# A change to a kernel

A Trainium2 kernel in raw Bass. Each change is traced through the code before it is run; then its result is given, and at the end why.

## The inputs

From the reference program:

~~~python
D_MODEL = 2048
BATCH = 1
SEQ = 256
DEPTH = 1
MIX_WIDTH = D_MODEL
DIFF_WIDTH = MIX_WIDTH // 2
MLA_WIDTH = MIX_WIDTH - DIFF_WIDTH
DH_DIFF = 64
DV_DIFF = 2 * DH_DIFF
H_DIFF = DIFF_WIDTH // DV_DIFF
QK_NOPE = 128
QK_ROPE = 64
QK_HEAD = QK_NOPE + QK_ROPE
V_MLA = 128
H_MLA = MLA_WIDTH // V_MLA
Q_LORA = 512
KV_LORA = 256
ROPE_THETA = 10000.0
D_FF = ((8 * D_MODEL + 3 * 256 - 1) // (3 * 256)) * 256
REL_BUCKETS = 32
REL_MAX_DIST = 128
Q_BLOCK = 128
EPS = 1e-6
Q_DIFF_COLS = H_DIFF * 2 * DH_DIFF
K_DIFF_COLS = H_DIFF * 2 * DH_DIFF
V_DIFF_COLS = H_DIFF * DV_DIFF
IN_COLS = Q_DIFF_COLS + K_DIFF_COLS + V_DIFF_COLS + Q_LORA + KV_LORA + QK_ROPE
CONV_WIDTH = D_MODEL // 2
CONV_K = 3
HEAD_DIM = 128
ATTN_WIDTH = D_MODEL // 2
N_HEADS = ATTN_WIDTH // HEAD_DIM
D_FF_2 = 4 * D_MODEL
BLOCK_Q = 128
SPLIT_SIZES = (CONV_WIDTH, CONV_WIDTH, CONV_WIDTH,
               ATTN_WIDTH, ATTN_WIDTH, ATTN_WIDTH,
               N_HEADS, D_MODEL, D_MODEL)
def setup_inputs(seed=0):
    out = dict(first_inputs(seed))
    for name, value in second_inputs(seed + 1).items():
        if name != "x":
            out[name + "_2"] = value
    return out
def setup_inputs(seed=0):
    import zlib
    import numpy as np
    out = dict(_drawn_inputs(seed))
    spreads = {}
    factors = {'g_norm1': 8.0,
     'g_q_diff': 8.0,
     'g_k_diff': 8.0,
     'lambda_vecs': 8.0,
     'g_subln': 8.0,
     'g_q_a': 8.0,
     'g_kv_a': 8.0,
     'g_q_mla': 8.0,
     'g_k_mla': 8.0,
     'g_norm2': 6.931,
     'g_mix_2': 3.077,
     'b_gate_2': 8.0,
     'g_mlp_2': 15.387,
     'g_final_2': 7.314,
     'b_f_2': 4.275}
    for name, (base, spread) in spreads.items():
        noise = np.random.default_rng([zlib.crc32(name.encode()), seed]).standard_normal(out[name].shape)
        drawn = base * np.exp(spread * noise) if base else spread * noise
        out[name] = __import__('jax').numpy.asarray(drawn.astype(out[name].dtype))
    for name, factor in factors.items():
        out[name] = (out[name] * factor).astype(out[name].dtype)
    return out
~~~

## The kernel

This version passes the check below. Parts that the changes do not touch are left out, as marked.

~~~python
import concourse.bass as bass
from concourse import mybir
from contextlib import ExitStack, contextmanager
import math
import numpy as np
F32 = mybir.dt.float32
F32R = mybir.dt.float32r
ACT = mybir.ActivationFunctionType
ALU = mybir.AluOpType
AX = mybir.AxisListType
P = 128
S = 256
# ... lines 13 to 98 left out
        after = [0, 1] if v == 0 else [v // DU + 1]
# ... lines 100 to 116 left out
class Ledger:
# ... lines 118 to 121 left out
    def next(self, kind):
        self.n[kind] = self.n.get(kind, 0) + 1
        return self.value(kind, self.n[kind])
    def value(self, kind, n, times=1):
        if self.i is None or not self.per.get(kind, 0):
# ... lines 127 to 131 left out
    def turns(self, i, count, per):
        before = dict(self.n)
        self.i, self.per = i, {"load": per.get("split", 0) // DU, **per}
        yield
        self.i = None
        made = {k: self.n[k] - before.get(k, 0) for k in self.n if self.n[k] != before.get(k, 0)}
        assert all(per.get(k, 0) == m for k, m in made.items()), (made, per)
        for k, m in made.items():
            self.n[k] += (count - 1) * m
def build(nc, A, out, scr_bias, scr_x):
    ctx = ExitStack()
    with ctx:
        def sb(name, shape, dt=F32, c=ctx):
            return c.enter_context(nc.sbuf_tensor(name, shape, dt))
        def sem(name):
            return ctx.enter_context(nc.semaphore(name))
# ... lines 148 to 158 left out
            actT_lo = sb("actT_lo", [P, DC, S], F32R, c1)
        with ExitStack() as c1:
            q_nope = sb("q_nope", [P, H, S], F32, c1)
            k_nope = sb("k_nope", [P, H, S], F32, c1)
            q_rope = sb("q_rope", [P, H // 2, S], F32, c1)
            k_rope = sb("k_rope", [P, H // 2, S], F32, c1)
            v_mla = sb("v_mla", [P, TT, H * P], F32, c1)
        sb("stretch", [P, 2 * DC * S])
        x_res = sb("x_res", [P, TT, D])
        v_tok = sb("v_tok", [P, TT, H * P])
        wide = sb("wide", [P, TT, D])
        work = sb("work", [P, 2, TT * NW])
        stg, sq = work[:, 0, :], work[:, 1, :]
        tmp = sb("tmp", [P, 2, 2 * S])
        probs = sb("probs", [P, 4, S])
        att = sb("att", [P, 6 * S])
        attw = att[:, 0:2 * S].rearrange("p (t s) -> p t s", t=TT)
        attT = att[:, 2 * S:4 * S].rearrange("p (t s) -> p t s", t=TT)
        ostg = att[:, 4 * S:5 * S].rearrange("p (t d) -> p t d", t=TT)
        pst = att[:, 5 * S:6 * S].rearrange("p (t d) -> p t d", t=TT)
        cc = att[:, 0:4 * (S + 2)].rearrange("p (k s) -> p k s", k=4)
        cst = sb("cst", [P, C_END])
        cols1 = sb("cols1", [P, P])
        cols2 = sb("cols2", [P, P])
        mcol = sb("mcol", [P, len(PARTS), DC])
        part = sb("part", [P, NW])
        ssx = sb("ssx", [P, TT, D // NW])
        gains = sb("gains", [P, 256])
        gsub, gqr, gkr = gains[:, 0:128], gains[:, 128:192], gains[:, 192:256]
        turns_q = sb("turns_q", [P, 4, TT, ROPE // 2])
        bf = sb("bf", [P, H])
        lam = sb("lam", [P, 1])
        ss = sb("ss", [P, 16])
        rstd = sb("rstd", [P, 2, 16])
        half = sb("half", [P, 16])
        sspe = sb("sspe", [P, TT])
        kpe = sb("kpe", [P, TT, ROPE])
        kr = sb("kr", [P, TT, ROPE])
        rt = sb("rt", [P, 4, P])
        diag = rt[:, 0:TT, :]
        nmx = sb("nmx", [P, 4])
        rs = sb("rs", [P, 4])
        rr = sb("rr", [P, 4])
        ccol = sb("ccol", [P, DC, 32])
        ceff = sb("ceff", [P, TT, H])
        ones = sb("ones", [P, P])
        sel = sb("sel", [P, 2])
        f_raw = sb("f_raw", [P, DC, H])
        f_both = sb("f_both", [P, DC, 2 * H], F32R)
        lf = sb("lf", [P, 6, TT * H])
        cT = sb("cT", [P, S])
        relb = sb("relb", [32, H])
        lsc = sb("lsc", [P, 4])
        rows = tmp[:, 0, :].rearrange("p (a n) -> p a n", a=4)
        lvec = tmp[:, 1, 0:256]
        mirror = att[:, 0:P]
        lprod = tmp[:, 1, 256:384].rearrange("p (a d) -> p a d", a=2)
        hot = v_tok[0:32, 0, 0:512]
        brow = v_tok[0:H, 1, 0:512]
        gains_row = probs[0:1, :, :].rearrange("p a s -> p (a s)")
        gbias = probs[:, :, :].rearrange("p a s -> p (a s)").rearrange("p (g n) -> p g n", g=2)
        ident = cst[:, C_ID:C_ID + P]
        tri = cst[:, C_TRI:C_TRI + P]
        r_mix, r_mix2, r_mlp = kpe[:, 0, 0:TT], kpe[:, 0, TT:2 * TT], kpe[:, 1, 0:TT]
        cos = cst[:, C_COS:C_COS + 64].rearrange("p (t d) -> p t d", t=TT)
        sin = cst[:, C_SIN:C_SIN + 64].rearrange("p (t d) -> p t d", t=TT)
        cmask = cst[:, C_MASK:C_MASK + P]
        early = [early_mix[:, 0, :], early_mix[:, 1, :], wide[:, 0, :], wide[:, 1, :]]
        qT = x_res[:, 0, :].rearrange("p (h s) -> p h s", h=H)
        kT = x_res[:, 1, :].rearrange("p (h s) -> p h s", h=H)
        biasW = wide[:, :, :].rearrange("p t n -> p (t n)")[:, 0:H * 384]
        biasE = biasW.rearrange("p (h m) -> p h m", h=H)
        grow = v_tok[:, :, :].rearrange("p t n -> p (t n)")
        acc = [ctx.enter_context(nc.psum_tensor(f"acc{i}", [P, TT, NW], F32)) for i in range(3)]
        bank = [ctx.enter_context(nc.psum_tensor(f"bank{i}", [P, NW], F32)) for i in range(2)]
        lgt = acc[2][:, :, :].rearrange("p b (t s) -> p (b t) s", t=2)
        lgt2 = acc[2][:, :, 0:S]
        attT3 = att[:, 2 * S:2 * S + 3 * P]
        raw_in = [sem(f"raw_in{i}") for i in range(RAW)]
        early_in = [sem(f"early_in{i}") for i in range(PRO_RING)]
# ... lines 239 to 244 stand in the diff
        bank_hi = sem("bank_hi")
        tmp_ready = sem("tmp_ready")
        tmp_used = sem("tmp_used")
        stg_ready = sem("stg_ready")
        act_ready = sem("act_ready")
        sq_ready = sem("sq_ready")
        ss_ready = sem("ss_ready")
        rstd_ready = sem("rstd_ready")
        rstd_used = sem("rstd_used")
        lgt_full = sem("lgt_full")
        lgt_scaled = sem("lgt_scaled")
        nmx_ready = sem("nmx_ready")
        p_ready = sem("p_ready")
        attw_ready = sem("attw_ready")
        o_ready = sem("o_ready")
        diag_ready = sem("diag_ready")
        ach = sem("ach")
        dch = sem("dch")
        pch = sem("pch")
        rows_in = sem("rows_in")
        cst_in = sem("cst_in")
        hot_in = sem("hot_in")
        gain_in = sem("gain_in")
        x_in = sem("x_in")
        part_ready = sem("part_ready")
        mod_ready = sem("mod_ready")
        brow_ready = sem("brow_ready")
        brow_out = sem("brow_out")
        bias_in = sem("bias_in")
        rows2_in = sem("rows2_in")
        bf_in = sem("bf_in")
        c_ready = sem("c_ready")
        col_ready = sem("col_ready")
        ada_used = sem("ada_used")
        lam_exp = sem("lam_exp")
        xb_in = sem("xb_in")
        gt_in = sem("gt_in")
        gt1_bias = sem("gt1_bias")
        gt2_bias = sem("gt2_bias")
        gt_used = sem("gt_used")
        xg_ready = sem("xg_ready")
        xg_summed = sem("xg_summed")
        x_ready = sem("x_ready")
        x_saved = sem("x_saved")
        gb_in = [sem(f"gb_in{i}") for i in range(2)]
        gb_used = sem("gb_used")
        f_in = sem("f_in")
        f_hi_ready = sem("f_hi_ready")
        f_split = sem("f_split")
        f_full = sem("f_full")
        f_copied = sem("f_copied")
        f_abs = sem("f_abs")
        f_exp = sem("f_exp")
        lf_ready = sem("lf_ready")
        c_taken = sem("c_taken")
        facc_done = sem("facc_done")
        const_set = sem("const_set")
        lam_sum = sem("lam_sum")
        conv_ready = sem("conv_ready")
        h_scaled = sem("h_scaled")
        h_ready = sem("h_ready")
        merged_ready = sem("merged_ready")
        r_kept = sem("r_kept")
        y_ready = sem("y_ready")
        y_scaled = sem("y_scaled")
        r_last = sem("r_last")
        y_out = sem("y_out")
        def window(v):
            todo = {-7: [("mirror", 0)], -6: [("mirror", 1)], -5: [("qk", 0), ("mirror", 2)], -4: [("mirror", 3)],
                    -3: [("mirror", 4), ("qkN", 0), ("qk", 2)], -2: [("mirror", 5), ("qkT", 0)],
                    -1: [("qkN", 2), ("v", 4)], 0: [("qkT", 2)], 7: [("qk", 1)], 9: [("qkN", 1)], 11: [("qkT", 1)],
                    15: [("qk", 3)], 17: [("qkN", 3)], 19: [("qkT", 3)], 23: [("v", 5)]}.get(v, [])
            w = v - 24
            if w == 7:
                todo.append(("lat0",))
            if w == 9:
                todo.append(("lat0N",))
            if w == 11:
                todo.append(("lat0T",))
            if w == 15:
                todo.append(("lat1",))
            if w == 16:
                todo.append(("lat1N",))
            if w == 18:
# ... lines 329 to 338 stand in the diff
                        todo.append((s, h))
            return todo
        def heads_at(u, exp_lag=0):
            todo = []
            order = (("haE", 1), ("ha", 0)) if exp_lag else (("ha", 0), ("haE", 0))
            for s, lag in (("hT", 3), ("ho", 4), ("haW", 1 + exp_lag)) + order:
                if u >= lag and (u - lag) % 2 == 0 and (u - lag) // 2 < H:
                    todo.append((s, (u - lag) // 2))
            return todo
        conv_cols = [base * 1024 + half_ * NW for half_ in range(2) for base in (1, 2, 0)]
        UNITS = DU * len(LOADS_W)
        block = ctx.enter_context(nc.Block())
        @block.sync
        def _(sp):
            n = [0]
            def load(view, i=None, per=0, width=NW, kind="w"):
                k = n[0]
                assert ORDER[k] == kind
                if i is not None:
                    assert ORDER[k - RAW:k + 1] == ORDER[k - RAW + per:k + 1 + per]
                before = ORDER[:max(k - RAW + 1, 0)]
                if before:
                    count = before.count(before[-1])
                    each = 1 if before[-1] == "a" else DU
                    step = each * ORDER[k:k + per].count(before[-1])
                    sem_, m = (lo_ready, DU * count) if before[-1] == "w" else (part_ready, sums_by(NPRO + count - 1))
                    sp.wait_ge(sem_, m if i is None or not step else i * step + m)
                kc = view.shape[1]
                dst = raw[:, k % RAW, :].rearrange("p (k n) -> p k n", k=kc)[:, :, 0:width]
                sp.dma_start(dst, view).then_inc(raw_in[k % RAW], 16)
                n[0] += 1
                if kind == "w":
                    for _ in range(2):
                        if asked[0] < NPRO:
                            early_ada()
                    while ORDER[n[0]:n[0] + 1] == "a":
                        ada(i, per)
            asked = [0]
            def columns_of(a):
                kind, k0, n_ = GROUPS[LOAD_OF[a][0]]
                r, col, high = LOAD_OF[a][1], kind * D + k0 * P, DC // n_ * P
                return A["w_ada"][r * high:(r + 1) * high, col:col + n_ * P].rearrange("(k p) n -> p k n", p=P), n_ * P
            def early_ada():
                a = asked[0]
                asked[0] += 1
                if a >= PRO_RING:
                    used = a - PRO_RING
                    if used < LEAD:
                        sp.wait_ge(ada_used, used + 1)
                    elif last_of_group(used):
                        sp.wait_ge(part_ready, sums_by(used))
                    else:
                        sp.wait_ge(ada_used, used + 1 - (LOAD_OF[used][0] - 2))
                view, width = columns_of(a)
                sp.dma_start(early[a % PRO_RING].rearrange("p (k n) -> p k n", n=width), view) \
                    .then_inc(early_in[a % PRO_RING], 16)
            def ada(i=None, per=0):
                a = NPRO + LOADS_A.index(n[0])
                if a < WIDE:
                    view, width = columns_of(a)
                    load(view, i, per, width=width, kind="a")
                    return
                r, col = a % 4 * 4 * P, GT2 * D + (a - WIDE) // 4 * NW
                load(A["w_ada"][r:r + 4 * P, bass.ds(col if i is None else i * NW + col, NW)]
                     .rearrange("(k p) n -> p k n", p=P), i, per, kind="a")
            def group(w, row, rows_, col, width=NW, i=None, per=0):
                for r in range(row, row + rows_, 4 * P):
                    load(w[r:r + 4 * P, bass.ds(col, width)].rearrange("(k p) n -> p k n", p=P), i, per, width)
            def loop(count, per, body):
                start = n[0]
                with sp.Fori(0, count) as i:
                    body(i)
                assert n[0] - start == per and per % RAW == 0
                n[0] += (count - 1) * per
            def pairs(w, row, rows_):
                per = rows_ // (4 * P) * 2
                def body(i):
                    for g in range(2):
                        group(w, row, rows_, i * (2 * NW) + g * NW, i=i, per=per)
                loop(D // (2 * NW), per, body)
# ... lines 419 to 489 left out
        def _(pe):
            L = Ledger()
            def wait_bank():
                m = L.n.get("bank", 0)
# ... lines 494 to 500 left out
            def unit(p, act, k0, first, last, width=NW, todo=()):
                u = L.n.get("unit", 0)
                if first:
                    m = L.n.get(("acc", p), 0)
# ... lines 505 to 516 left out
                run(todo)
# ... lines 518 to 566 left out
            def run(todo):
                for s in todo:
# ... lines 569 to 599 left out
            def normed_ready():
                base = L.n.get("tmp", 0)
# ... lines 602 to 651 left out
            def lgt_wait():
                m = L.n.get(("acc", 2), 0)
                L.next(("acc", 2))
                if m:
                    pe.wait_ge(acc_free[2], m)
            def da(h):
                if h in (0, 4):
                    for g in (h // 4, h // 4 + 2):
                        for t in range(TT):
                            taken(fills["qk", g, t])
                if h == 4:
                    pe.wait_ge(acc_free[1], 3)
                lgt_wait()
                for c in range(2):
                    for t in range(TT):
                        ins = pe.matmul(lgt[:, 2 * c + t, :], qT[64 * c:64 * c + 64, h, t * P:(t + 1) * P],
                                        kT[64 * c:64 * c + 64, h, :], start=True, stop=True)
                ins.then_inc(lgt_full, 1)
            def dc(h):
                taken(fills["p", h])
                b, m = wait_bank()
                for t in range(TT):
                    for k in range(TT):
                        ins = pe.matmul(bank[b][:, t * P:(t + 1) * P], attT[:, k, t * P:(t + 1) * P],
                                        v_tok[:, k, h * P:(h + 1) * P], start=(k == 0), stop=(k == 1))
                ins.then_inc(bank_full[b], 1)
            def dd(h):
                pe.wait_ge(o_ready, h + 1)
                fills["out", h] = turn(lambda j: ostg[:, j, :], 2)
            def ha(h):
                taken(fills["q", h // 2, 0])
                taken(fills["q", h // 2, 1])
                taken(fills["k", h // 2, 0])
                taken(fills["k", h // 2, 1])
                lgt_wait()
                r0 = 64 * (h % 2)
                for t in range(TT):
                    pe.matmul(lgt2[:, t, :], q_nope[:, h, t * P:(t + 1) * P], k_nope[:, h, :], start=True, stop=False)
                for t in range(TT):
                    ins = pe.matmul(lgt2[:, t, :], q_rope[r0:r0 + 64, h // 2, t * P:(t + 1) * P],
                                    k_rope[r0:r0 + 64, h // 2, :], start=False, stop=True)
                ins.then_inc(lgt_full, 1)
            def ho(h, v):
                taken(fills["p", h])
                b, m = wait_bank()
                for k in range(TT):
                    ins = pe.matmul(bank[b][:, 0:S], v[:, k, h * P:(h + 1) * P], attT[:, k, :], start=(k == 0),
                                    stop=(k == 1))
                ins.then_inc(bank_full[b], 1)
                fills["out", H + h] = (b, m)
            stages.update({"mirror": mirror_chunk, "qkT": qkT, "lat0T": lambda: latT(4), "lat1T": lambda: latT(2), "qbT": lambda g: qkvT("q", g),
                           "kvbT": lambda g: qkvT("k", g), "da": da, "db": attwT, "dc": dc, "dd": dd,
                           "ha": ha, "hT": attwT, "ho": lambda h: ho(h, v_mla)})
            first_units = [(p, k_) for k0, n_ in SEGMENTS for p in (1, 0, 2) for k_ in range(k0, k0 + n_, UC)]
            normed = 0
            for u, (p, k_) in enumerate(first_units):
                if k_ // UC >= normed:
                    normed = k_ // UC + 1
                    pe.wait_ge(h_ready, normed)
                unit(p, ACTT, k_, k_ == 0, k_ + UC == DC, todo=window(u - 24))
            for v in range(24):
                unit(1 - (v // 8) % 2, ACTT, UC * (v % 8), v % 8 == 0, v % 8 == 7, todo=window(v))
            for w in range(16):
                unit(w // 8, ACTT, UC * (w % 8), w % 8 == 0, w % 8 == 7, NW if w < 8 else KV_LORA + ROPE,
                     window(24 + w))
            for w in range(16, 24):
                if w == 16:
                    pe.wait_ge(tmp_used, L.n["tmp"])
                unit((w // 2) % 2, MIXT, 8 + UC * (w % 2), w % 2 == 0, w % 2 == 1, 2 * QKH, window(24 + w))
            for w in range(24, 28):
                if w == 24:
                    pe.wait_ge(tmp_used, L.n["tmp"])
                p, pair = w % 2, KV_PAIR[w - 24]
                m = L.n[("acc", pair)]
                L.next(("acc", pair))
                pe.wait_ge(acc_free[pair], m)
                u0 = L.n["unit"] - (w % 2)
                pe.wait_ge(lo_ready, u0 + 2)
                L.next("unit")
                for c in range(2):
                    for t in range(TT):
                        for s, (x, wt) in enumerate(((0, w_hi), (0, w_lo), (1, w_hi))):
                            ins = pe.matmul(acc[pair][:, t, :], MIXT[x][:, 12 + c, t * P:(t + 1) * P],
                                            wt[:, (u0 + c) % SPL, p * NW:(p + 1) * NW], start=c == 0 and s == 0,
# ... lines 736 to 741 stand in the diff
                for j in range(UC):
                    taken(fills["out", h + j])
            for u in range(16):
                if u < 4:
                    outputs_taken(UC * u)
                unit((u // 4) % 2, MIXT, UC * (u % 4), u % 4 == 0, u % 4 == 3, todo=window(52 + u) + heads_at(u))
            for g in range(4):
                at = {j: lambda j=j: run(heads_at(16 + j)) for j in range(3)} if g == 0 else None
                group(g % 2, MIXT, 8, k0=8, at=at, ready=(lambda j: outputs_taken(H + UC * j)) if g == 0 else None)
            normT(0, 4)
            ready = normed_ready()
            def turn_stage(i=None):
                for k in range(0, 4, 2):
                    turn(lambda j: stg[:, (j % 2) * NW + (k + j // 2) * P:(j % 2) * NW + (k + j // 2 + 1) * P], 4)
            def down(extra, at=None):
                for g in range(4):
                    if g == 0:
                        extra()
                    group(g % 2, MIXT, 4, at=at(g) if at else None)
            def x_group(n):
                pe.wait_ge(xg_ready, n)
                for k in range(4 * ((n - 1) % 4), 4 * ((n - 1) % 4) + 4, 2):
                    turn(lambda j: x_res[:, j % 2, (k + j // 2) * P:(k + j // 2 + 1) * P], 4)
            def split_taken():
                n0 = L.n["bank"] - 2
                def f():
                    for n_ in (n0, n0 + 1):
                        m = n_ // 2 + 1
                        pe.wait_ge(bank_free[n_ % 2], m if L.i is None else m + L.i * (L.per["bank"] // 2))
                return f
            group(0, ACTT, DC, at={j: lambda j=j: normT(2 * j + 4, 2 * j + 6) for j in range(6)}, ready=ready)
            group(1, ACTT, DC)
            pe.wait_ge(stg_ready, L.next("stg"))
            turn_stage()
            def ffn1(i):
                taken_ = split_taken()
                group(0, ACTT, DC)
                group(1, ACTT, DC)
                down(taken_)
                pe.wait_ge(stg_ready, L.next("stg"))
                turn_stage()
            turn_ = {"unit": 24, ("acc", 0): 3, ("acc", 1): 3, "stg": 1}
            loop(4, {**turn_, "bank": 4, "groups": 1, "load": 16}, ffn1)
            loop(F1 // NW - 6, {**turn_, "bank": 2}, ffn1)
            ffn1(None)
            down(split_taken(), at=lambda g: {1: lambda: x_group(4 + g)} if g else None)
            L.n["act"] = F1 // NW
            ready = normed_ready()
            def halfT(k, what):
                src = (sq, stg)[what]
                if k == 0:
                    if what == 0:
                        pe.wait_ge(stg_ready, L.next("stg"))
                    else:
                        pe.wait_ge(act_ready, L.next("act"))
                turn(lambda j: src[:, (j % 2) * NW + (k + j // 2) * P:(j % 2) * NW + (k + j // 2 + 1) * P], 4)
            gateT = {1: lambda: halfT(0, 1), 3: lambda: halfT(2, 1)}
            for g in range(6):
                at = None
                if g == 0:
                    at = {1: lambda: x_group(8)}
                if g == 3:
                    at = gateT
                if g % 3 == 2:
                    at = {1: lambda: [halfT(0, 0), halfT(2, 0)]}
                if g % 3 == 1:
                    L.next("act")
                group(g % 2, ACTT, DC, at=at, ready=ready if g == 0 else None)
            def copyT(g):
                pe.wait_ge(act_ready, L.next("act"))
                for t in range(TT):
                    fills["qk2", g, t] = turn(lambda j: stg[:, t * NW + j * P:t * NW + (j + 1) * P], 4)
            def forget():
                pe.wait_ge(f_split, 1)
                lgt_wait()
                for k in range(DC):
                    pe.matmul(acc[2][0:2 * H, 0, 0:S], f_both[:, k, :], actT_hi[:, k, :], start=k == 0, stop=False)
                    ins = pe.matmul(acc[2][0:H, 0, 0:S], f_both[:, k, 0:H], actT_lo[:, k, :], start=False,
                                    stop=k == DC - 1)
                ins.then_inc(f_full, 1)
# ... lines 822 to 911 left out
        def _(act):
# ... lines 913 to 916 left out
            def split():
                u = L.n.get("split", 0)
# ... lines 919 to 928 left out
            def run(todo):
                for s in todo:
                    if s[0] in stages:
                        stages[s[0]](*s[1:])
            def unit(todo=()):
                split()
                L.next("unit")
                run(todo)
# ... lines 937 to 942 left out
            def sum_ready(ago=0):
                act.wait_ge(unit_used, L.value("unit", L.n["unit"] - ago))
            def next_bank():
                m = L.n.get("bank", 0)
# ... lines 947 to 950 left out
            def skip_banks(n):
                L.n["bank"] = L.n.get("bank", 0) + n
# ... lines 953 to 998 left out
                act.activation(junk, x_res[:, 1, :], ACT.Square, accum_out=ss[:, 1:2]).then_inc(ss_ready, 1)
            def square(dst, src):
                act.activation(dst, src, ACT.Square).then_inc(sq_ready, 1)
            def loop(count, per, body):
                with act.Fori(0, count) as i:
                    with L.turns(i, count, per):
                        body(i)
            b_ada = lambda name: A["b_ada"][0, PARTS.index(name) * D:(PARTS.index(name) + 1) * D]
            for name, src in (("gqa", A["g_q_a"][0, :]), ("gkva", A["g_kv_a"][0, :]), ("sh1", b_ada("sh1")),
                              ("sc1", b_ada("sc1")), ("sh2", b_ada("sh2"))):
                at_, k = ROWS1[name]
                act.dma_start(rows[at_:at_ + k, 0, :], src.rearrange("(k p) -> k p", p=P)).then_inc(rows_in, 16)
            act.dma_start(x_res[:, :, :], A["x"][0, :, :].rearrange("(t p) n -> p t n", p=P)).then_inc(x_in, 16)
            act.wait_ge(col_ready, 1)
            act.wait_ge(const_set, 3)
            act.activation(ccol[:, :, 0:1], cols1[:, 0:DC].unsqueeze(2), ACT.Silu).then_inc(c_ready, 1)
            act.wait_ge(x_in, 16)
            x_sums()
            def modulated(q):
                act.wait_ge(mod_ready, 2 * [k0 <= UC * q < k0 + n_ for k0, n_ in SEGMENTS].index(True) + 2)
                for k in range(UC * q, UC * q + UC):
                    ins = act.activation(xT[:, k, :], xT[:, k, :], ACT.Identity, scale=mcol[:, 1, k:k + 1],
                                         bias=mcol[:, 0, k:k + 1])
                ins.then_inc(h_scaled, 1)
            skip_banks(2)
            todo_of = {"columns": lambda n_: skip_banks(1), "gains": lambda: skip_banks(1), "rows": lambda: skip_banks(1),
                       "x": lambda k: bank_to(xT[:, k:k + 2, :].rearrange("p k s -> p (k s)")),
                       "part": lambda a: skip_banks(takes_bank("part", a))}
            for s in prologue():
                if s[0] in todo_of:
                    todo_of[s[0]](*s[1:])
            for _ in range(DU):
                split()
            modulated(0)
            for _ in range(AHEAD - DU):
                split()
            for q in pieces_of(1)[1:]:
                modulated(q)
            def qk_sums(g):
                sum_ready()
                before_sums()
                square(sq, acc[1 - g // 2][:, :, :].rearrange("p t n -> p (t n)"))
            def qk_out(g):
                dst = (qT, kT)[g // 2]
                for t in range(TT):
                    bank_to(dst[:, 4 * (g % 2):4 * (g % 2) + 4, t * P:(t + 1) * P], shape=4, weight=("gq", "gk")[g // 2])
            def v_out(g, p):
                sum_ready()
                act.activation(v_tok[:, :, (g % 2) * NW:(g % 2 + 1) * NW], acc[p][:, :, :], ACT.Copy) \
                    .then_inc(acc_free[p], 1)
            def v2_out(g, p):
                sum_ready()
                for t in range(TT):
                    ins = act.activation(v_tok[:, t, (g % 2) * NW:(g % 2 + 1) * NW], acc[p][:, t, :], ACT.Copy,
                                         scale=r_mix[:, t:t + 1])
                ins.then_inc(acc_free[p], 1)
            def lat0():
                sum_ready()
                before_sums()
                for t in range(TT):
                    ins = act.activation(sq[:, t * NW:(t + 1) * NW], acc[0][:, t, :], ACT.Square,
                                         accum_out=ss[:, t:t + 1])
                ins.then_inc(ss_ready, 1)
            def lat1():
                sum_ready()
                before_sums()
                act.activation(kpe[:, :, :], acc[1][:, :, KV_LORA:KV_LORA + ROPE], ACT.Copy)
                for t in range(TT):
                    act.activation(sq[:, t * NW + KV_LORA:t * NW + KV_LORA + ROPE],
                                   acc[1][:, t, KV_LORA:KV_LORA + ROPE], ACT.Square, accum_out=sspe[:, t:t + 1])
                    ins = act.activation(sq[:, t * NW:t * NW + KV_LORA], acc[1][:, t, 0:KV_LORA], ACT.Square,
                                         accum_out=ss[:, t:t + 1])
                ins.then_inc(ss_ready, 1)
            def qb(g):
                sum_ready()
                before_sums()
                for t in range(TT):
                    for h in range(2):
                        at_ = (2 * t + h) * QKH
                        ins = act.activation(sq[:, at_:at_ + QKH], acc[g % 2][:, t, h * QKH:(h + 1) * QKH], ACT.Square,
# ... lines 1079 to 1085 stand in the diff
                    act.activation(v_mla[:, t, 2 * g * P:2 * (g + 1) * P].rearrange("p (h n) -> p h n", h=2),
                                   a[:, t, :, P:2 * P], ACT.Copy)
                for t in range(TT):
                    for h in range(2):
                        at_ = 2 * t + h
                        ins = act.activation(sq[:, at_ * P:(at_ + 1) * P], a[:, t, h, 0:P], ACT.Square,
                                             accum_out=ss[:, at_:at_ + 1])
                ins.then_inc(sq_ready, 1)
            def qkvT(nope, rope_, g, weight):
                bank_to(nope[:, 2 * g:2 * g + 2, :].rearrange("p h s -> p (h s)"), weight=weight)
                bank_to(rope_[:, g, :], S)
            def daE(h):
                act.wait_ge(nmx_ready, L.next("nmx"))
                for j in range(4):
                    ins = act.activation(probs[:, j, :], probs[:, j, :], ACT.Exp, bias=nmx[:, j:j + 1],
                                         accum_out=rs[:, j:j + 1])
                ins.then_inc(p_ready, 1)
            def pT(h):
                bank_to(attT[:, :, :].rearrange("p k s -> p (k s)"))
            def dc(h):
                b = next_bank()
                before_sums()
                for t in range(TT):
                    ins = act.activation(sq[:, t * P:(t + 1) * P], bank[b][:, t * P:(t + 1) * P], ACT.Square,
                                         scale=rr[:, t:t + 1], accum_out=ss[:, t:t + 1])
                ins.then_inc(ss_ready, 1)
                act.activation(ostg.rearrange("p t d -> p (t d)"), bank[b][:, 0:TT * P], ACT.Copy) \
                    .then_inc(bank_free[b], 1)
            def haE(h):
                act.wait_ge(nmx_ready, L.next("nmx"))
                for t in range(TT):
                    ins = act.activation(probs[:, t, :], lgt2[:, t, :], ACT.Exp, bias=nmx[:, t:t + 1], scale=SC_M,
                                         accum_out=rs[:, t:t + 1])
                ins.then_inc(p_ready, 1)
            stages.update({"mirror": lambda n_: bank_to(biasW[:, n_ * NW:(n_ + 1) * NW]), "qk": qk_sums, "qkT": qk_out, "v": lambda g: v_out(g, {4: 2, 5: 1}[g]),
                      "lat0": lat0, "lat0T": lambda: [scaled(k, cols1[:, ROWS1["gqa"][0]:]) for k in range(2)],
                      "lat1": lat1, "lat1T": lambda: scaled(0, cols1[:, ROWS1["gkva"][0]:]),
                      "qb": qb, "qbT": lambda g: qkvT(q_nope, q_rope, g, "gqn"), "kvb": kvb,
                      "kvbT": lambda g: qkvT(k_nope, k_rope, g, "gkn"), "daE": daE, "db": pT, "dc": dc,
                      "dd": lambda h: bank_hi_to(mixT_hi[:, h, :], S), "haE": haE, "hT": pT,
                      "ho": lambda h: bank_hi_to(mixT_hi[:, H + h, :], S)})
            for u in range(24):
                unit(window(u - 24))
                for q in modulated_at(u):
                    modulated(q)
                if u == 10:
                    act.wait_ge(lam_sum, 1)
                    act.activation(lsc[:, 2:4], lsc[:, 0:2], ACT.Exp).then_inc(lam_exp, 1)
            for v in range(52):
                unit(window(v))
            for u in range(16):
                unit(window(52 + u) + heads_at(u))
                if u % 4 == 3:
                    p, n_ = (u // 4) % 2, u // 4
                    sum_ready()
                    act.activation(wide[:, :, n_ * NW:(n_ + 1) * NW], acc[p][:, :, :], ACT.Copy) \
                        .then_inc(acc_free[p], 1)
            for g in range(4):
                if g == 0:
                    at = {j: lambda j=j: run(heads_at(16 + j)) for j in range(3)}
                else:
                    at = {0: lambda g=g: group_sums(g - 1)}
                units(4, at)
            group_sums(3)
            act.wait_ge(mod_ready, len(PROLOGUE) + 4)
            for k in range(2):
                scaled(k, mcol[:, 4, :], mcol[:, 3, :])
            def silu_gate(first=False):
                sum_ready()
                if not first:
                    act.wait_ge(stg_ready, L.value("stg", L.n["stg"]))
                act.activation(sq, acc[0][:, :, :].rearrange("p t n -> p (t n)"), ACT.Silu).then_inc(act_ready, 1)
            def hidden_hi():
                for k in range(2):
                    bank_hi_to(mixT_hi[:, 2 * k:2 * k + 2, :].rearrange("p k s -> p (k s)"))
            L.n["stg"] = 4 + 2 + 4 + 4
            units(16, {**{j: lambda j=j: scaled(j + 2, mcol[:, 4, :], mcol[:, 3, :]) for j in range(6)},
                       7: lambda: silu_gate(first=True)})
            L.next("stg")
            hidden_hi()
# ... lines 1166 to 1178 left out
            def stage(p, scale, ff=ACT.Copy):
                sum_ready()
# ... lines 1181 to 1244 left out
            for u in range(16):
                unit()
                if u % 4 == 3:
                    p = (u // 4) % 2
                    sum_ready()
# ... lines 1250 to 1252 left out
            for g in range(4):
                units(4, {j: lambda j=j: run(heads_at(16 + j, 1)) for j in range(3)} if g == 0 else None)
                sum_ready()
# ... lines 1256 to 1294 left out
        def _(pool):
# ... lines 1296 to 1336 left out
            sizes = {"qk": (64, 16), "lat0": (Q_LORA, 2), "lat1": (KV_LORA, 2), "qb": (QKH, 4), "kvb": (QKH, 4), "dc": (P, 2)}
# ... lines 1338 to 1360 left out
        def _(dve):
# ... lines 1362 to 1365 left out
            def split():
                u = L.n.get("split", 0)
# ... lines 1368 to 1374 left out
            def run(todo):
                for s in todo:
                    if s[0] in stages:
                        stages[s[0]](*s[1:])
            def unit(todo=()):
                split()
                L.next("unit")
                run(todo)
# ... lines 1383 to 1457 left out
            def sum_ready():
                dve.wait_ge(unit_used, L.value("unit", L.n["unit"]))
            def free(p):
                dve.sem_inc(acc_free[p], 1)
            def next_bank():
                m = L.n.get("bank", 0)
# ... lines 1464 to 1626 left out
            def qbN(g):
# ... lines 1628 to 1642 left out
            def kvb(g):
# ... lines 1644 to 1647 left out
            def kvbN(g):
# ... lines 1649 to 1715 left out
            stages.update({"mirror": lambda n_: turned(), "qk": qk, "qkN": qkN, "qkT": lambda g: see_banks(2), "lat0N": lambda: lat(0, Q_LORA), "lat0T": lambda: latT(4), "lat1N": lat1,
                      "lat1T": lambda: latT(2), "qbN": qbN, "qbT": lambda g: see_banks(2), "kvb": kvb,
                      "kvbN": kvbN, "kvbT": lambda g: see_banks(2), "da": da, "daW": daW,
# ... lines 1719 to 1731 left out
            for g in range(4):
# ... lines 1733 to 1735 left out
                sum_ready()
# ... lines 1737 to 1748 left out
            def hidden():
                sum_ready()
# ... lines 1751 to 1761 left out
            def add_down(dst, g):
                sum_ready()
# ... lines 1764 to 1792 left out
            for last in (False, True):
                for g in range(4):
                    units(2)
                    sum_ready()
# ... lines 1797 to 1805 left out
            def conv_prod(p):
                sum_ready()
# ... lines 1808 to 1924 left out
            def gate(p, n_):
                sum_ready()
# ... lines 1927 to 2037 left out
~~~

## The check

Each version is built for the chip and then run in the instruction-level simulator with its race detector on. The run must end, and the outputs must be finite and agree with the reference within bounds. A version can fail by a data race, a semaphore race, a deadlock, NaN or inf, wrong values, a read of memory that it has not written, or a refusal by the build. The simulator fills memory that was never written with NaN and refuses most reads of bytes that still belong to an earlier tile.

## Change 1, to the kernel above

~~~diff
--- before.py
+++ after.py
@@ -239,6 +239,7 @@
         hi_ready = sem("hi_ready")
         lo_ready = sem("lo_ready")
         unit_used = sem("unit_used")
+        kv_summed = sem("kv_summed")
         acc_free = [sem(f"acc_free{i}") for i in range(3)]
         bank_full = [sem(f"bank_full{i}") for i in range(2)]
         bank_free = [sem(f"bank_free{i}") for i in range(2)]
@@ -329,10 +330,10 @@
                 todo.append(("lat1T",))
             todo += {17: [("qb", 0)], 18: [("qbN", 0)], 19: [("qb", 1)], 20: [("qbT", 0), ("qbN", 1)],
                      21: [("qb", 2)], 22: [("qbT", 1), ("qbN", 2)], 23: [("qb", 3)],
-                     24: [("qbT", 2), ("qbN", 3)]}.get(w, [])
-            todo += {25: [("qbT", 3), ("kvb", 0), ("kvbN", 0), ("kvb", 1)], 26: [("kvbT", 0), ("kvbN", 1)],
-                     27: [("kvbT", 1), ("kvb", 2)], 28: [("kvbN", 2), ("kvb", 3)],
-                     29: [("kvbT", 2), ("kvbN", 3)], 30: [("kvbT", 3)]}.get(w, [])
+                     24: [("kvb", 0), ("qbT", 2), ("qbN", 3)]}.get(w, [])
+            todo += {25: [("qbT", 3), ("kvbN", 0), ("kvb", 1)], 26: [("kvbT", 0), ("kvbN", 1), ("kvb", 2)],
+                     27: [("kvbT", 1), ("kvbN", 2), ("kvb", 3)], 28: [("kvbT", 2), ("kvbN", 3)],
+                     29: [("kvbT", 3)]}.get(w, [])
             for s, lag in (("dd", 10), ("dcN", 7), ("dc", 6), ("db", 5), ("daW", 3), ("daE", 2), ("da", 1)):
                 for h in range(H):
                     if v - lag == 6 * h - h // 4:
@@ -736,6 +737,8 @@
                                             stop=c == 1 and s == 2)
                     if p == 1:
                         ins.then_inc(unit_used, 1)
+                if p == 0:
+                    ins.then_inc(kv_summed, 1)
                 run(window(24 + w))
                 modulate()
             def outputs_taken(h):
@@ -1079,7 +1082,10 @@
                                              accum_out=ss[:, 2 * t + h:2 * t + h + 1])
                 ins.then_inc(ss_ready, 1)
             def kvb(g):
-                sum_ready(1 if g == 3 else 0)
+                if g % 2 == 0:
+                    act.wait_ge(kv_summed, g // 2 + 1)
+                else:
+                    sum_ready()
                 before_sums()
                 a = acc[KV_PAIR[g]][:, :, :].rearrange("p t (h n) -> p t h n", h=2)
                 for t in range(TT):
~~~

### Trace

1. Hunks in order.
- A new semaphore `kv_summed`.
- The `window` table, with w = v - 24. `("kvb", 0)` moves from 25 to the head of 24. `("kvb", 2)` moves from 27 to 26 and `("kvb", 3)` from 28 to 27. `kvbN` 2 and 3 move to 27 and 28, `kvbT` 2 and 3 to 28 and 29.
- PE: the last matmul of each p == 0 kv unit (w = 24, 26) increments `kv_summed`.
- ACT `kvb(g)`: even g waits on `kv_summed`, odd g on `sum_ready()`. It reads `acc[KV_PAIR[g]]` and writes `v_mla`, `sq`, `ss`.

2. Is `kv_summed` counted correctly? On PE `if p == 0: ins.then_inc(kv_summed, 1)` stands after the c loop, so `ins` is the matmul c=1, t=1, s=2. It comes once at w=24 (value 1) and once at w=26 (value 2). ACT waits `g // 2 + 1`: 1 for g=0, 2 for g=2. The Trainium skill's TensorE page says matmuls complete in program order, so the last one covers both t halves. For p == 0 the inner `unit_used` increment is skipped, so the instruction carries one update. There is one incrementer and no clear, so no semaphore race. The named semaphores stay below the 256 on the core, of which some are reserved.

3. Do odd g wait for enough? PE increments `unit_used` in both c trips at w=25, so it reaches the number of units including w=25 only when that unit is finished. ACT's `unit()` calls `L.next("unit")` before `run(todo)`, so `sum_ready()` at w=25 demands exactly the w=25 total. `kvb(3)` now stands at w=27, and ago=0 gives the w=27 total; the former `sum_ready(1)` belonged to w=28. The removed argument matches the move. With c=0 of w=25 alone the count is one short, so no early pass.

4. Can PE's w=24 depend on something that now stands behind `kvb(0)`? ACT at w=24 does split, then `kvb(0)`, then `qbT` 2. PE before its matmuls waits `tmp_used`, `acc_free[pair]` and `lo_ready` u0+2. The splits run AHEAD units ahead, so weights come from earlier turns. The `tmp` total is that of stages up to w=23. `acc_free[KV_PAIR[0]]` is the delicate one: if the pair were 1, it would be freed by `qbN(3)`, which on DVE now stands behind DVE's `kvb(0)`, and a circle would close. `KV_PAIR` is left out.

5. What do the printed lines say about `KV_PAIR`? In the passing version `kvbN(3)` stood at w=29. PE at w=28 runs `unit(0, ...)` on acc 0 and then `ha(0)`, which calls `lgt_wait` on acc 2. ACT's `haE(0)` at w=28 waits `nmx_ready`, which depends on that logit. So kv 3 could be in neither 0 nor 2, leaving pair 1. kv 0 may then be 0 or 2, both idle by w=24: acc 0 with `qbN(2)` at w=22, acc 2 after `da(7)` at v=42. Pair 1 would make PE wait for `qbN(3)`, which the printed lines do not exclude; this stays a residual risk.

6. Order of normalisation sets. The window formula places `dc(7)` at v = 41+6 = 47 (w=23) and `dcN(7)` at v=48 (w=24). Sets are thus made in the order qb3, dc7, kvb0, and consumed as `qbN(3)`, `dcN(7)`, `kvbN(0)`: the same order. Three sets are now outstanding while `rstd` has two slots. Does this block? The third would use qb3's slot, so its rstd must follow `qbN(3)`. For ACT's `kvb(0)` to proceed, `ss` must have been consumed for dc7. The slot for dc7 was qb2's, released by `qbN(2)` at w=22. So ACT proceeds, DVE `kvb(0)` follows, then `qbN(3)` releases the slot. This holds if `before_sums` waits for the sums being taken and not for DVE's use of the result; its body is left out. It already had to admit qb3 followed by dc7 in one window, with `qbN(3)` only in the next. A wait on the previous set's use would have stopped `dc(7)`, and `dcN(7)` would not be reached by DVE.

7. Is the accumulator read safely? ACT's last square carries `sq_ready`. `kvbN(g)` stands after DVE's `kvb`, whose body is left out. No `sum_ready` call is printed for DVE's `kvb`; the body itself cannot be inspected. The ACT reads follow the matmuls through `kv_summed`, and DVE's chain follows ACT's reads. ACT reads kv 0's pair and DVE reads acc 1 for qb3; these are different tensors and so different banks.

8. Reuse of pairs at w=25 to 28. PE w=25 at worst needs `qbN(3)`, in DVE's w=24; this waits only for PE w=24. PE w=26 at worst needs `kvbN(0)`, DVE w=25. PE w=27 on pair 1 needs `qbN(3)` or `kvbN(1)` at w=26. `kvb(2)` at w=26 waits PE w=26, after `kvbT` 0; PE issues those matmuls before `run`, so it has both. At w=28, acc 0 or acc 2 needs at most `kvbN(2)`, now in w=27, earlier than before. No circle.

9. Staging reuse. At each window the transpose of g precedes the normalising of g+1: 24 `qbT 2, qbN 3`; 25 `qbT 3, kvbN 0`; 26 `kvbT 0, kvbN 1`; 27 `kvbT 1, kvbN 2`; 28 `kvbT 2, kvbN 3`; 29 `kvbT 3`. DVE's `see_banks(2)` stands for each `kvbT`. Bank numbering is taken from the same lists on PE and ACT, so both shift alike, and `kvb` takes no bank.

10. `v_mla` is written one window earlier. It lies in a second `ExitStack` over the range where `actT_lo` was. Its readers through ACTT end at w=15, and `kv_summed` comes from PE after them, with matmuls completing in order. The later `ho` of head 0 runs at u=4. The `k` fills for pair 3 are at w=29, against `ha(6)` at u=12.

11. Weighing. No fault was established. The riskiest access is ACT's read of `acc[KV_PAIR[0]]` at w=24, closed by `act.wait_ge(kv_summed, g // 2 + 1)`. What remains is a deadlock if kv 0 used acc 1 or if `before_sums` waits for use rather than for taking. The forecast is that the check is passed.

Verdict before the run: it passes the check (chance of passing: 77 in 100).

### Result

The version passed the check. It also gave the right result on a Trainium2 chip.

## Why change 1 passed

A near version deadlocked:

~~~text
DeadlockException: Deadlock detected!
simulate(): machine quiescent with 38 timeline(s) still parked — deadlock:
  Core 0: ACT waits for PE, PE waits for ACT.
  The program has branches, so an instruction said to be still to come may never run.
  Core 0: ACT is stuck at I-9232 (EventSemaphore, just before kernel.py:1086): unit_used (Sem110) is 72 and must be >= 73. PE I-2713 (Matmult, kernel.py:734) would add 1, but comes 1
~~~

From that version to this one:

~~~diff
--- before.py
+++ after.py
@@ -240,4 +240,5 @@
         lo_ready = sem("lo_ready")
         unit_used = sem("unit_used")
+        kv_summed = sem("kv_summed")
         acc_free = [sem(f"acc_free{i}") for i in range(3)]
         bank_full = [sem(f"bank_full{i}") for i in range(2)]
@@ -737,4 +738,6 @@
                     if p == 1:
                         ins.then_inc(unit_used, 1)
+                if p == 0:
+                    ins.then_inc(kv_summed, 1)
                 run(window(24 + w))
                 modulate()
@@ -1080,5 +1083,8 @@
                 ins.then_inc(ss_ready, 1)
             def kvb(g):
-                sum_ready()
+                if g % 2 == 0:
+                    act.wait_ge(kv_summed, g // 2 + 1)
+                else:
+                    sum_ready()
                 before_sums()
                 a = acc[KV_PAIR[g]][:, :, :].rearrange("p t (h n) -> p t h n", h=2)
~~~

The riskiest place is ACT's `kvb(0)`, now run in the window of w=24. PE adds to `unit_used` for kv units only under `if p == 1`, so after w=24 the semaphore still stands at 72: 24 first units, 24 in the v loop, 16 for w 0 to 15 and 8 for w 16 to 23. ACT's ledger has already counted the w=24 unit, so `sum_ready()` asks for 73.

The near version made that wait, and its message says so: `unit_used` is 72 and must be >= 73. The add is in the matmul loop of w=25, behind PE's window 24. ACT, stuck at the head of its own window, cannot do the work PE needs. Likely that is the bank copy or square of a later stage, since the message does not name PE's wait.

Here the last matmul of each p == 0 unit does `ins.then_inc(kv_summed, 1)`, and ACT waits `g // 2 + 1`: 1 at w=24, 2 at w=26. The Trainium skill's TensorE page says matmuls complete in program order, so that increment covers the whole pair. Odd g run at w=25 and w=27, where both increments of `unit_used` have been issued, so `sum_ready()` can be met. The deciding rule comes from the code: a wait must not ask for a count that PE adds only after work queued behind that wait.

The trace in hindsight. The forecast was right. Steps 2 and 3 decided it: `kv_summed` is 1 and then 2, and the odd waits meet totals that PE reaches in the same unit. They did not spell out that the plain `sum_ready()` would need 73 against 72 at w=24. Steps 4 to 7 leaned on left-out lines: `KV_PAIR`, the body of `before_sums` and DVE's `kvb`. The completed run settles the two deadlock doubts: kv 0 does not close the circle through acc 1, and `before_sums` does not block on the third outstanding set. Step 10's placement of `v_mla` over `actT_lo` also rests on lines left out.

To carry over. When a consumer moves to the first half of a pair of units whose semaphore is incremented only in the second half, compare the ledger's expected count with the value the producer has really reached before its next dependence on that consumer.
